# Running sums of the two depthwise convolutions moved from SBUF to PSUM, with the pool product's outputs moved to other banks

A Trainium2 kernel in raw Bass, reviewed for correctness before it was run.

## The reference

~~~python
import jax, jax.numpy as jnp
from jax import lax
import numpy as np
D_MODEL = 1024
BATCH = 1
SEQ = 256
DEPTH = 2
DEC_BATCH = 8
DEC_SEQ = 8
PAST_LEN = 2048
PAGE_SIZE = 128
PLE_DIM = 256
W_POOL = 512
POOL_WINDOWS = (2, 4, 8, 16)
N_POOL_GROUPS = 4
POOL_GROUP = W_POOL // N_POOL_GROUPS
POOL_BUF = max(POOL_WINDOWS) - 1
W_SCONV = 512
SCONV_K = 3
W_CCONV = 512
CCONV_K = 31
D_FF = 2816
N_BRANCH = 3
IN_COLS = W_POOL + 3 * W_SCONV + 2 * W_CCONV + N_BRANCH * D_MODEL
EPS = 1e-6
kernel_name = "hybrid_pool_shortconv_conformer_decoder_step"
def rmsnorm(x, g):
    xf = x.astype(jnp.float32)
    y = xf * lax.rsqrt(jnp.mean(xf * xf, axis=-1, keepdims=True) + EPS)
    return (y * g.astype(jnp.float32)).astype(x.dtype)
def layernorm(x, g, b):
    xf = x.astype(jnp.float32)
    mu = jnp.mean(xf, axis=-1, keepdims=True)
    xc = xf - mu
    y = xc * lax.rsqrt(jnp.mean(xc * xc, axis=-1, keepdims=True) + EPS)
    return (y * g.astype(jnp.float32) + b.astype(jnp.float32)).astype(x.dtype)
def swiglu(x, wg, wu, wd):
    return (jax.nn.silu(x @ wg) * (x @ wu)) @ wd
def causal_dwconv(buf, x, w):
    xp = jnp.concatenate([buf.astype(x.dtype), x], axis=1)
    c = x.shape[-1]
    out = lax.conv_general_dilated(xp, w[:, None, :].astype(x.dtype), window_strides=(1,), padding='VALID',
                                   dimension_numbers=('NWC', 'WIO', 'NWC'), feature_group_count=c)
    k = w.shape[0]
    return out, xp[:, xp.shape[1] - (k - 1):]
def pool_mixer(buf, a, pos0, pool_w, pool_scale):
    n, l, _ = a.shape
    ap = jnp.concatenate([buf.astype(a.dtype), a], axis=1)
    cs = jnp.pad(jnp.cumsum(ap.astype(jnp.float32), axis=1), ((0, 0), (1, 0), (0, 0)))
    pos = pos0 + jnp.arange(l)
    means = []
    for gi, w in enumerate(POOL_WINDOWS):
        sl = slice(gi * POOL_GROUP, (gi + 1) * POOL_GROUP)
        s = cs[:, POOL_BUF + 1:POOL_BUF + 1 + l, sl] - cs[:, POOL_BUF + 1 - w:POOL_BUF + 1 - w + l, sl]
        cnt = jnp.minimum(w, pos + 1).astype(jnp.float32)
        means.append(s / cnt[None, :, None])
    m = (jnp.concatenate(means, axis=-1) - a.astype(jnp.float32)).astype(a.dtype)
    m = m.reshape(n, l, N_POOL_GROUPS, POOL_GROUP)
    y = jnp.einsum('blgc,gcd->blgd', m, pool_w).reshape(n, l, W_POOL)
    return y * pool_scale, ap[:, ap.shape[1] - POOL_BUF:]
def mixer(u, bpool, bsc, bcf, pos0, P, i):
    n, l, _ = u.shape
    z = u @ P['w_in'][i]
    o = 0
    a = z[..., o:o + W_POOL]; o += W_POOL
    v = z[..., o:o + W_SCONV]; o += W_SCONV
    bg = z[..., o:o + W_SCONV]; o += W_SCONV
    cg = z[..., o:o + W_SCONV]; o += W_SCONV
    ga = z[..., o:o + W_CCONV]; o += W_CCONV
    gg = z[..., o:o + W_CCONV]; o += W_CCONV
    gates = jax.nn.sigmoid(z[..., o:].reshape(n, l, N_BRANCH, D_MODEL))
    ya, nb_pool = pool_mixer(bpool, a, pos0, P['pool_w'][i], P['pool_scale'][i])
    cv, nb_sc = causal_dwconv(bsc, cg * v, P['sc_conv'][i])
    yb = bg * cv
    glu = ga * jax.nn.sigmoid(gg)
    cc, nb_cf = causal_dwconv(bcf, glu, P['cf_conv'][i])
    yc = jax.nn.silu(layernorm(cc + P['cf_conv_b'][i], P['cf_ln_g'][i], P['cf_ln_b'][i]))
    m = (gates[:, :, 0] * (ya @ P['w_pool_out'][i])
         + gates[:, :, 1] * (yb @ P['w_sc_out'][i])
         + gates[:, :, 2] * (yc @ P['w_cf_out'][i]))
    return m @ P['w_o'][i], nb_pool, nb_sc, nb_cf
def trunk(x, p, bpool, bsc, bcf, pos0, P):
    h = x
    npool, nsc, ncf = [], [], []
    for i in range(DEPTH):
        f = swiglu(rmsnorm(h, P['g_f1_pre'][i]), P['w_f1_gate'][i], P['w_f1_up'][i], P['w_f1_down'][i])
        h = h + 0.5 * rmsnorm(f, P['g_f1_post'][i])
        mo, a1, a2, a3 = mixer(rmsnorm(h, P['g_mix_pre'][i]), bpool[i], bsc[i], bcf[i], pos0, P, i)
        h = h + rmsnorm(mo, P['g_mix_post'][i])
        f = swiglu(rmsnorm(h, P['g_f2_pre'][i]), P['w_f2_gate'][i], P['w_f2_up'][i], P['w_f2_down'][i])
        h = h + 0.5 * rmsnorm(f, P['g_f2_post'][i])
        gate = jax.nn.sigmoid(rmsnorm(h, P['g_ple_pre'][i]) @ P['w_ple_gate'][i])
        h = h + rmsnorm((p[i] @ P['w_ple_proj'][i]) * gate, P['g_ple_post'][i])
        npool.append(a1); nsc.append(a2); ncf.append(a3)
    return rmsnorm(h, P['g_final']), jnp.stack(npool), jnp.stack(nsc), jnp.stack(ncf)
def setup_inputs(seed: int = 0) -> dict:
    key = jax.random.key(seed)
    ks = iter(jax.random.split(key, 64))
    f32 = jnp.float32
    def nrm(shape, scale=1.0):
        return jax.random.normal(next(ks), shape, f32) * scale
    def gain(shape):
        return 1.0 + 0.05 * jax.random.normal(next(ks), shape, f32)
    d = {}
    d['x_prompt'] = nrm((BATCH, SEQ, D_MODEL))
    d['x_sample'] = nrm((DEC_BATCH, DEC_SEQ, D_MODEL))
    d['p_prompt'] = nrm((DEPTH, BATCH, SEQ, PLE_DIM))
    d['p_sample'] = nrm((DEPTH, DEC_BATCH, DEC_SEQ, PLE_DIM))
    d['state_pool'] = nrm((DEPTH, DEC_BATCH, POOL_BUF, W_POOL))
    d['state_sconv'] = nrm((DEPTH, DEC_BATCH, SCONV_K - 1, W_SCONV))
    d['state_cconv'] = nrm((DEPTH, DEC_BATCH, CCONV_K - 1, W_CCONV), 0.5)
    d['g_f1_pre'] = gain((DEPTH, D_MODEL))
    d['w_f1_gate'] = nrm((DEPTH, D_MODEL, D_FF), D_MODEL ** -0.5)
    d['w_f1_up'] = nrm((DEPTH, D_MODEL, D_FF), D_MODEL ** -0.5)
    d['w_f1_down'] = nrm((DEPTH, D_FF, D_MODEL), D_FF ** -0.5)
    d['g_f1_post'] = gain((DEPTH, D_MODEL))
    d['g_mix_pre'] = gain((DEPTH, D_MODEL))
    d['w_in'] = nrm((DEPTH, D_MODEL, IN_COLS), D_MODEL ** -0.5)
    d['pool_w'] = nrm((DEPTH, N_POOL_GROUPS, POOL_GROUP, POOL_GROUP), POOL_GROUP ** -0.5)
    d['pool_scale'] = gain((DEPTH, W_POOL))
    d['w_pool_out'] = nrm((DEPTH, W_POOL, D_MODEL), W_POOL ** -0.5)
    d['sc_conv'] = nrm((DEPTH, SCONV_K, W_SCONV), SCONV_K ** -0.5)
    d['w_sc_out'] = nrm((DEPTH, W_SCONV, D_MODEL), W_SCONV ** -0.5)
    d['cf_conv'] = nrm((DEPTH, CCONV_K, W_CCONV), CCONV_K ** -0.5)
    d['cf_conv_b'] = nrm((DEPTH, W_CCONV), 0.01)
    d['cf_ln_g'] = gain((DEPTH, W_CCONV))
    d['cf_ln_b'] = nrm((DEPTH, W_CCONV), 0.01)
    d['w_cf_out'] = nrm((DEPTH, W_CCONV, D_MODEL), W_CCONV ** -0.5)
    d['w_o'] = nrm((DEPTH, D_MODEL, D_MODEL), D_MODEL ** -0.5)
    d['g_mix_post'] = gain((DEPTH, D_MODEL))
    d['g_f2_pre'] = gain((DEPTH, D_MODEL))
    d['w_f2_gate'] = nrm((DEPTH, D_MODEL, D_FF), D_MODEL ** -0.5)
    d['w_f2_up'] = nrm((DEPTH, D_MODEL, D_FF), D_MODEL ** -0.5)
    d['w_f2_down'] = nrm((DEPTH, D_FF, D_MODEL), D_FF ** -0.5)
    d['g_f2_post'] = gain((DEPTH, D_MODEL))
    d['g_ple_pre'] = gain((DEPTH, D_MODEL))
    d['w_ple_gate'] = nrm((DEPTH, D_MODEL, D_MODEL), D_MODEL ** -0.5)
    d['w_ple_proj'] = nrm((DEPTH, PLE_DIM, D_MODEL), PLE_DIM ** -0.5)
    d['g_ple_post'] = gain((DEPTH, D_MODEL))
    d['g_final'] = gain((D_MODEL,))
    return d
def reference(x_prompt, x_sample, p_prompt, p_sample, state_pool, state_sconv, state_cconv,
              g_f1_pre, w_f1_gate, w_f1_up, w_f1_down, g_f1_post,
              g_mix_pre, w_in, pool_w, pool_scale, w_pool_out, sc_conv, w_sc_out,
              cf_conv, cf_conv_b, cf_ln_g, cf_ln_b, w_cf_out, w_o, g_mix_post,
              g_f2_pre, w_f2_gate, w_f2_up, w_f2_down, g_f2_post,
              g_ple_pre, w_ple_gate, w_ple_proj, g_ple_post, g_final):
    P = dict(g_f1_pre=g_f1_pre, w_f1_gate=w_f1_gate, w_f1_up=w_f1_up, w_f1_down=w_f1_down, g_f1_post=g_f1_post,
             g_mix_pre=g_mix_pre, w_in=w_in, pool_w=pool_w, pool_scale=pool_scale, w_pool_out=w_pool_out,
             sc_conv=sc_conv, w_sc_out=w_sc_out, cf_conv=cf_conv, cf_conv_b=cf_conv_b, cf_ln_g=cf_ln_g,
             cf_ln_b=cf_ln_b, w_cf_out=w_cf_out, w_o=w_o, g_mix_post=g_mix_post,
             g_f2_pre=g_f2_pre, w_f2_gate=w_f2_gate, w_f2_up=w_f2_up, w_f2_down=w_f2_down, g_f2_post=g_f2_post,
             g_ple_pre=g_ple_pre, w_ple_gate=w_ple_gate, w_ple_proj=w_ple_proj, g_ple_post=g_ple_post,
             g_final=g_final)
    dt = x_prompt.dtype
    zp = jnp.zeros((DEPTH, BATCH, POOL_BUF, W_POOL), dt)
    zs = jnp.zeros((DEPTH, BATCH, SCONV_K - 1, W_SCONV), dt)
    zc = jnp.zeros((DEPTH, BATCH, CCONV_K - 1, W_CCONV), dt)
    y_prompt, npool_p, nsc_p, ncf_p = trunk(x_prompt, p_prompt, zp, zs, zc, 0, P)
    y_sample, npool_s, nsc_s, ncf_s = trunk(x_sample, p_sample, state_pool, state_sconv, state_cconv, PAST_LEN, P)
    return (y_prompt, y_sample, npool_p, nsc_p, ncf_p, npool_s, nsc_s, ncf_s)
_drawn_inputs = setup_inputs
def setup_inputs(seed=0):
    import zlib
    import numpy as np
    out = dict(_drawn_inputs(seed))
    spreads = {}
    factors = {'cf_conv_b': 7.31,
     'cf_ln_g': 2.829,
     'cf_ln_b': 27.532,
     'g_f2_post': 3.034,
     'g_ple_pre': 4.13,
     'pool_scale': 2.955}
    for name, (base, spread) in spreads.items():
        noise = np.random.default_rng([zlib.crc32(name.encode()), seed]).standard_normal(out[name].shape)
        drawn = base * np.exp(spread * noise) if base else spread * noise
        out[name] = __import__('jax').numpy.asarray(drawn.astype(out[name].dtype))
    for name, factor in factors.items():
        out[name] = (out[name] * factor).astype(out[name].dtype)
    return out
~~~

## The kernel before

This version passed the check below.

Parts that the change does not touch are left out, as marked.

~~~python
from contextlib import ExitStack
import concourse.bass as bass
from concourse import mybir
F32 = mybir.dt.float32
F32R = mybir.dt.float32r
ALU = mybir.AluOpType
ACT = mybir.ActivationFunctionType
P = 128
DEPTH = 2
D = 1024
DFF = 2816
W = 512
PLE = 256
SEQ, NSEQ, SLEN = 256, 8, 8
T = SEQ + NSEQ * SLEN
TPAD = 384
DT, FT, WT, PT = D // P, DFF // P, W // P, PLE // P
EPS = 1e-6
CK, SK, WMAX = 31, 3, 16
CH, SH, AH = CK - 1, SK - 1, WMAX - 1
def padded(h):
    return h + SEQ + NSEQ * (h + SLEN)
PHASES = [("f1_up", FT // 2, DT), ("f1_dn", DT // 2, FT // 2),
# ... lines 24 to 28 left out
PAIRS = {n: p for n, p, _ in PHASES}
HALF = {n: t * P for n, _, t in PHASES}
PAIR0 = {n: sum(p for _, p, _ in PHASES[:i]) for i, (n, _, _) in enumerate(PHASES)}
NPAIR = sum(PAIRS.values())
NHALF = 4 * NPAIR
HMAX = max(HALF.values())
_MOVED = [("f1_up", 4 * PAIRS["f1_up"]), ("glu", 8), ("short", 8), ("pool", 4), ("bgate", 4),
# ... lines 36 to 38 left out
NMOVED = sum(k for _, k in _MOVED)
_SQ = [("post1", DT), ("pre1", DT), ("ln", WT), ("post2", DT), ("pre2", DT),
       ("post3", DT), ("pre3", DT), ("post4", DT), ("pre4", DT)]
SQ0 = {n: sum(k for _, k in _SQ[:i]) for i, (n, _) in enumerate(_SQ)}
NSQ = sum(k for _, k in _SQ)
STAT = {n: i for i, (n, _) in enumerate(_SQ)}
NSTAT = len(_SQ)
X0 = {"b1": 0, "m": DT, "b2": 2 * DT, "b3": 3 * DT, "b4": 4 * DT}
NX = 5 * DT
XH0 = {"b1": 0, "m": DT - 1, "b2": 2 * DT - 1, "b3": 3 * DT - 2, "b4": 4 * DT - 3}
NXH = 5 * DT - 4
SIG0 = {"f1": 0, "glu": FT, "gate0": FT + WT, "gate1": FT + WT + DT, "gate2": FT + WT + 2 * DT,
        "f2": FT + WT + 3 * DT, "pg": 2 * FT + WT + 3 * DT}
NSIG = 2 * FT + WT + 4 * DT
TAPS = [(k, t) for k in range(CK) for t in (0, 1)]
TAPS[12:12] = [(0, 3)]
TAPS += [(k, 2) for k in range(CK)]
TAP_AT = {u: i for i, u in enumerate(TAPS)}
NTAP = 2 * len(TAPS)
RING3 = 4
_COLS = [("g_f1_post", DT), ("g_mix_pre", DT), ("g_mix_post", DT), ("g_f2_pre", DT), ("g_f2_post", DT),
         ("g_ple_pre", DT), ("g_ple_post", DT), ("g_next", DT), ("pool_scale", WT), ("cf_conv_b", WT),
         ("cf_ln_g", WT), ("cf_ln_b", WT), ("sc_conv", SK * WT), ("cf_conv", CK * WT)]
COL = {n: sum(k for _, k in _COLS[:i]) for i, (n, _) in enumerate(_COLS)}
NCOL = sum(k for _, k in _COLS)
FIRST_G = DEPTH * NCOL
COUNTS = FIRST_G + DT
NPAR = COUNTS + WT * AH
HISTORY = [WT * NSEQ * k for k in (CH, SH, AH)]
STATES = [WT * (NSEQ + 1) * k for k in (CH, SH, AH)]
def trunk(nc, x, par, side, early, w_proj, streams, y, states):
    with ExitStack() as ctx:
        def sb(name, cols, dt=F32, where=ctx):
            return where.enter_context(nc.sbuf_tensor(name, [P, *cols], dt))
        def sem(name):
            return ctx.enter_context(nc.semaphore(name))
# ... lines 75 to 101 left out
        with ExitStack() as ffn:
            mid_hi = sb("mid_hi", [FT, T], F32R, ffn)
            mid_lo = sb("mid_lo", [FT, T], F32R, ffn)
        cbuf = sb("cbuf", [WT, padded(CH)])
        sbuf = sb("sbuf", [WT, padded(SH)])
        abuf = sb("abuf", [WT, padded(AH)])
        bg = sb("bg", [WT, T])
        cc = sb("cc", [WT, T])
        y0_hi = sb("y0_hi", [WT, T], F32R)
        y0_lo = sb("y0_lo", [WT, T], F32R)
        y1_hi = sb("y1_hi", [WT, T], F32R)
        y1_lo = sb("y1_lo", [WT, T], F32R)
        win = sb("win", [2, padded(AH)])
        pmf = sb("pmf", [T])
        gate = sb("gate", [DT, T])
        ps = ctx.enter_context(nc.psum_tensor("ps", [P, 8, 512], F32))
        STATB = 7
        bc = ps[:, STATB, 64:64 + T]
        FIRST_BANKS = (4, 5, 6, 3)
        PROJ = DT * PT * P
        proj_raw = gate[:, :, :].rearrange("p k t -> p (k t)")[:, 0:PROJ]
        proj_hi = x_hi[:, :, :].rearrange("p k t -> p (k t)")[:, 0:PROJ]
        proj_lo = x_lo[:, :, :].rearrange("p k t -> p (k t)")[:, 0:PROJ]
        PROJ_BANKS = (4, 5, 6, 3, 2, 0, 1, 3)
        PROJ_DVE = 3
        POOLW_BANKS = (4, 5, 6, 0)
        loaded = sem("loaded")
        loaded_rest = sem("loaded_rest")
        raw_in = [sem("raw_in0"), sem("raw_in1")]
        early_in = sem("early_in")
        side_in = sem("side_in")
        const_ready = sem("const_ready")
        w_hi = sem("w_hi")
        w_lo = sem("w_lo")
        halves_done = sem("halves_done")
        moved = sem("moved")
        squared = sem("squared")
        f_out = sem("f_out")
        summed = sem("summed")
        stat_full = sem("stat_full")
        root_ready = sem("root_ready")
        rinv_ready = sem("rinv_ready")
        bc_full = sem("bc_full")
        rb_ready = sem("rb_ready")
        par_ready = sem("par_ready")
        step_t = sem("step_t")
        h_ready = sem("h_ready")
        xhi_ready = sem("xhi_ready")
        x0_hi = sem("x0_hi")
        proj_in = sem("proj_in")
# ... lines 152 to 216 left out
        def pad_sample(t, hist_rows, at, n=SLEN):
            return t[:, hist_rows + SEQ:].rearrange("p (s w) -> p s w", w=hist_rows + SLEN)[:, :, at:at + n]
        def part(i, buf, hist_rows, tile, at):
            row = buf[:, tile, :]
            return pad_sample(row, hist_rows, at) if i else pad_prompt(row, hist_rows, at)
        def tok(i, row):
            return sample(row) if i else prompt(row)
        STEP = [ga[:, 0, :], ga[:, 1, :], gb[:, 0, :], gb[:, 1, :]]
        CHASE_SQ = [sg[:, i, :] for i in range(RING3)] + [sq[:, i, :] for i in range(2)]
# ... lines 226 to 263 left out
        def _(pe):
            WARM_SUM, WARM_X = 4, 9
# ... lines 266 to 343 left out
            def narrow(L, ph, kt, rhs_hi, rhs_lo):
                for j in range(4):
                    wait_half(L, ph, 0, j)
                    for c in range(2):
                        q = 2 * j + c
                        pe.wait_ge(moved, v_moved(L, ph, q) - 4)
                        for k in range(kt):
                            mm = products(ps[:, q % 4, 0:T], j, k * 2 * P + c * P, rhs_hi[:, k, :], rhs_lo[:, k, :],
                                          k == 0, k == kt - 1)
                    mm.then_inc(halves_done, 1)
            pe.wait_ge(const_ready, 6)
            with pe.Fori(0, DEPTH) as L:
                first_pair(L, "f1_up", L * NX, None)
                pair_of_x(L, "f1_up", 1, v_moved(L, "f1_up", 4), banks_free=True)
                with pe.Fori(2, PAIRS["f1_up"]) as i:
                    pair_of_x(L, "f1_up", i, v_moved(L, "f1_up", 4 * i))
                down(L, "f1_dn", v_moved(L, "f1_up", 4 * PAIRS["f1_up"] - 3), 0, 0)
                keep_warm(WARM_SUM)
                sums(L, "post1")
                spread(L, "post1")
                keep_warm(WARM_X)
                first_pair(L, "glu", v_x(L, "b1", -1), "pre1")
                pair_of_x(L, "glu", 1, v_moved(L, "glu", 4), banks_free=True)
                for ph in ("short", "pool", "bgate", "gate0"):
                    for i in range(PAIRS[ph]):
                        pair_of_x(L, ph, i, v_moved(L, ph, 4 * i))
                pe.wait_ge(yb_ready, L * WT + WT)
                narrow(L, "out0", WT, y0_hi, y0_lo)
                pair_of_x(L, "gate1", 0, v_moved(L, "gate1", 0))
                def pool_products(L, _):
                    pe.wait_ge(pw_split, L * 2 + 4)
                    for g in range(WT):
                        pe.wait_ge(pm_ready, L * WT + g + 1)
                        if g == 3:
                            pe.wait_ge(moved, v_moved(L, "gate1", 4))
                        out = ps[:, POOLW_BANKS[g], 0:T]
                        whi, wlo = pw_hi[:, g * P:(g + 1) * P], pw_lo[:, g * P:(g + 1) * P]
                        pe.matmul(out, whi, y1_hi[:, g, :], start=True, stop=False)
                        pe.matmul(out, whi, y1_lo[:, g, :], start=False, stop=False)
                        pe.matmul(out, wlo, y1_hi[:, g, :], start=False, stop=True).then_inc(poolw_done, 1)
                pair_of_x(L, "gate1", 1, v_moved(L, "gate1", 4), {1: pool_products})
                pe.wait_ge(moved, v_moved(L, "poolw", WT - 1))
                narrow(L, "out1", WT, y0_hi, y0_lo)
                pe.wait_ge(ln_sum, L * (WT - 1) + WT - 1)
                pe.matmul(bc, meanw[:, :], pmf[:, :], start=True, stop=True).then_inc(ln_mean, 1)
                pair_of_x(L, "gate2", 0, v_moved(L, "gate2", 0), {2: sums, 3: spread}, "ln")
                pair_of_x(L, "gate2", 1, v_moved(L, "gate2", 4))
                pe.wait_ge(yc_even, L * 2 + 2)
                pe.wait_ge(yc_odd, L * 2 + 2)
                narrow(L, "out2", WT, y1_hi, y1_lo)
                pair_of_x(L, "wo", 0, v_moved(L, "out2", 8), xl=v_x(L, "m", -1))
                for j in range(4):
                    wait_half(L, "wo", 1, j)
                    pe.wait_ge(f_out, v_f(L, 1, j))
                    for k in range(DT):
                        mm = products(ps[:, j, 0:T], j, k * P, x_hi[:, k, :], x_lo[:, k, :], k == 0, k == DT - 1)
                    mm.then_inc(halves_done, 1)
                keep_warm(WARM_SUM)
                sums(L, "post2")
                spread(L, "post2")
# ... lines 404 to 440 left out
        def _(act):
            def split(L, ph, pair, j):
# ... lines 443 to 445 left out
                n = HALF[ph]
                act.activation(w_hi_sb[:, j, 0:n], raw[:, j, 0:n], ACT.Copy).then_inc(w_hi, 1)
            def square(src, L, name, m, par):
                act.wait_ge(summed, v_sq(L, name, m - 2))
                act.activation(sq[:, par, :], src, ACT.Square).then_inc(squared, 1)
            def finish_root(L, name):
# ... lines 452 to 454 left out
                e = eps[:, 1:2] if twice == 4.0 else eps[:, 0:1]
                act.activation(root[:, :], ps[:, STATB, 0:3], ACT.Sqrt, bias=e, scale=twice / width).then_inc(root_ready, 1)
            def keep_rb(L, name):
                act.wait_ge(bc_full, v_stat(L, name))
                act.activation(rb[:, :], bc, ACT.Copy).then_inc(rb_ready, 1)
            def output(src, L, name, m, par, gain):
                square(src, L, name, m, par)
                act.activation(f[:, bass.ds(m, 1), :] if not isinstance(m, int) else f[:, m, :], src, ACT.Copy,
                               scale=cur[:, bass.ds(COL[gain] + m, 1)] if not isinstance(m, int)
                               else cur[:, COL[gain] + m:COL[gain] + m + 1]).then_inc(f_out, 1)
            def last_output(src, L, name, m, par, gain, nxt):
                square(src, L, name, m, par)
# ... lines 467 to 471 left out
                if name == "post4":
                    split(*nxt, 2)
                    split(*nxt, 3)
                act.activation(f[:, m, :], src, ACT.Copy, scale=cur[:, COL[gain] + m:COL[gain] + m + 1]).then_inc(f_out, 1)
            def keep_product(L, q):
                act.wait_ge(proj_done, L * DT + q + 1)
                act.activation(gate[:, q, :], ps[:, PROJ_BANKS[q], 0:T], ACT.Copy).then_inc(proj_act, 1)
            def chase(L, n, pre, gain):
                if n == 2:
                    keep_product(L, 3)
                    keep_product(L, 4)
                for m in range(1, DT + 1):
                    if m < DT:
# ... lines 485 to 487 left out
                        act.activation(x_hi[:, m, :], h[:, m, :], ACT.Copy,
                                       scale=cur[:, COL[gain] + m:COL[gain] + m + 1]).then_inc(xhi_ready, 1)
                    else:
                        act.wait_ge(h_ready, L * 4 * DT + n * DT + m)
# ... lines 492 to 520 left out
            def ffn(L, up, dn, after, name, gain):
                up_step(L, up, up, 1, 0, split_from=2)
                if up == "f1_up":
                    act.wait_ge(early_in, L * 16 + 16)
                    act.activation(p_hi[:, :], p_raw, ACT.Copy).then_inc(pw_hi_ready, 1)
                    act.activation(pw_hi[:, :], pw_raw, ACT.Copy).then_inc(pw_hi_ready, 1)
                with act.Fori(2, PAIRS[up]) as i:
                    up_step(L, up, up, i, i - 1)
                up_step(L, up, dn, 0, PAIRS[up] - 1)
                if up == "f2_up":
                    act.wait_ge(proj_in, L * 16 + 16)
                    act.wait_ge(halves_done, v_half(L, up, PAIRS[up] - 1, 3) + 4)
                    act.activation(proj_hi, proj_raw, ACT.Copy).then_inc(proj_hi_ready, 1)
                act.preload_act_table(ACT.Sqrt)
                with act.Fori(1, PAIRS[dn]) as i:
# ... lines 536 to 538 left out
            def product3(L):
# ... lines 540 to 545 left out
                if k > RING3:
                    act.wait_ge(tap3, L * (CK - 1) + k - RING3)
                c = COL["cf_conv"] + k * WT + 3
                for i in range(2):
# ... lines 550 to 570 left out
            with act.Fori(0, DEPTH) as L:
# ... lines 572 to 582 left out
                            act.wait_ge(moved, v_moved(L, "glu", 4 * pair + j))
                            act.activation(sg[:, j // 2, :], gb[:, j // 2, :], ACT.Sigmoid).then_inc(sig, 1)
                for nxt in (("short", 1), ("pool", 0), ("bgate", 0), ("gate0", 0)):
                    for j in range(4):
                        split(L, *nxt, j)
                        product3(L)
                gates(L, "gate0", "gate0", "gate0", 0, "gate0", 1)
                for j in range(4):
                    split(L, "out0", 0, j)
                    sigmoid(gate[:, 4 + j, :], ga[:, j % 2, :], L, "gate0", 4 + j)
                    product3(L)
                for j in range(4):
                    split(L, "gate1", 0, j)
                    product3(L)
                for j in range(4):
                    split(L, "gate1", 1, j)
                    sigmoid(gate[:, j, :], ga[:, j % 2, :], L, "gate1", j)
                    product3(L)
                for j in range(4):
                    split(L, "out1", 0, j)
                    sigmoid(gate[:, 4 + j, :], ga[:, j % 2, :], L, *(("gate1", 4 + j) if j < 2 else ("gate1b", j - 2)))
                    if j == 1:
                        for g in range(WT):
                            act.wait_ge(poolw_done, L * WT + g + 1)
                            act.activation(y0_hi[:, g, :], ps[:, POOLW_BANKS[g], 0:T], ACT.Copy,
                                           scale=cur[:, COL["pool_scale"] + g:COL["pool_scale"] + g + 1]).then_inc(ya_hi, 1)
                for j in range(4):
                    split(L, "gate2", 0, j)
                for j in range(4):
                    split(L, "gate2", 1, j)
                    if j < 2:
                        for t in (2 * j, 2 * j + 1):
                            act.wait_ge(ln_step, L * 3 * WT + t + 1)
                            square(cc[:, t, :], L, "ln", t, t % 2)
                    sigmoid(gate[:, j, :], ga[:, j % 2, :], L, "gate2", j)
                    if j == 2:
                        act.preload_act_table(ACT.Sqrt)
                        finish_root(L, "ln")
                        act.preload_act_table(ACT.Sigmoid)
                for t in range(WT):
                    act.wait_ge(ln_step, L * 3 * WT + WT + t + 1)
                    act.activation(sg[:, t, :], cc[:, t, :], ACT.Sigmoid,
                                   scale=cur[:, COL["cf_ln_g"] + t:COL["cf_ln_g"] + t + 1],
                                   bias=cur[:, COL["cf_ln_b"] + t:COL["cf_ln_b"] + t + 1]).then_inc(ln_sig, 1)
                for j in range(4):
                    split(L, "out2", 0, j)
                    sigmoid(gate[:, 4 + j, :], ga[:, j % 2, :], L, "gate2", 4 + j)
                    if j < 2:
                        for t in (j, j + 2):
                            act.wait_ge((silu_even, silu_odd)[j], L * 2 + t // 2 + 1)
                            act.activation(y1_hi[:, t, :], cc[:, t, :], ACT.Copy).then_inc(yc_hi, 1)
                for j in range(4):
                    if j < 3:
                        split(L, "wo", 0, j)
                    for m in (2 * j, 2 * j + 1):
                        act.wait_ge(added, L * 2 * DT + DT + m + 1)
                        act.activation(x_hi[:, m, :], f[:, m, :], ACT.Copy).then_inc(xhi_ready, 1)
                act.preload_act_table(ACT.Sqrt)
                split(L, "wo", 0, 3)
# ... lines 642 to 679 left out
        def _(dve):
# ... lines 681 to 685 left out
            def add_square(L, name, m, par, src=None):
# ... lines 687 to 691 left out
                else:
                    dve.wait_ge(summed, v_sq(L, name, m - 1))
                    dve.tensor_tensor(ssq[:, 0:T], ssq[:, 0:T], src, ALU.add).then_inc(summed, 1)
            def invert(L, name):
                dve.wait_ge(root_ready, v_stat(L, name))
                dve.reciprocal(rinv[:, :], root[:, :]).then_inc(rinv_ready, 1)
            def keep_product(L, q):
                dve.wait_ge(proj_done, L * DT + q + 1)
                dve.tensor_copy(gate[:, q, :], ps[:, PROJ_BANKS[q], 0:T]).then_inc(proj_dve, 1)
            EARLY_ADDS = 5
            def boundary(L, n, b, post, pre, gain, nxt):
                g = COL[gain]
                def step(i):
                    if i >= len(STEP):
                        dve.wait_ge(h_ready, L * 4 * DT + n * DT + i - len(STEP) + 1)
                    if i == DT - 1:
                        dve.wait_ge(f_out, v_f(L, n, i))
                    dve.tensor_tensor(STEP[i % len(STEP)], f[:, i, :], bc, ALU.mult).then_inc(step_t, 1)
                def x_low(m):
                    if m == 0:
# ... lines 712 to 714 left out
                    dve.scalar_tensor_tensor(x_lo[:, m, :], h[:, m, :], cur[:, g + m:g + m + 1],
                                             x_hi[:, m, :].bitcast(F32), ALU.mult, ALU.subtract).then_inc(x_ready, 1)
                if n == 2:
                    keep_product(L, 0)
# ... lines 719 to 725 left out
                dve.wait_ge(step_t, L * 4 * DT + n * DT + 1)
                dve.tensor_tensor(h[:, 0, :], h[:, 0, :], STEP[0], ALU.add).then_inc(h_ready, 1)
                step(1)
                dve.wait_ge(h_ready, L * 4 * DT + n * DT + 1)
                if n == 2:
                    dve.wait_ge(proj_done, x_over_proj(L, 0))
                dve.tensor_scalar(x_hi[:, 0, :], h[:, 0, :], cur[:, g:g + 1], None, ALU.mult).then_inc(x0_hi, 1)
                x_low(0)
                step(2)
# ... lines 735 to 751 left out
            def move(out, bank):
                dve.tensor_tensor(out, ps[:, bank, 0:T], rb[:, :], ALU.mult).then_inc(moved, 1)
            def up_step(L, ph, which, nxt, pair, prev_pair, banks, split_from=0):
                for j in range(4):
# ... lines 756 to 777 left out
                if up == "f2_up":
                    dve.wait_ge(proj_hi_ready, L + 1)
                    dve.tensor_tensor(proj_lo, proj_raw, proj_hi.bitcast(F32), ALU.subtract).then_inc(proj_split, 1)
                down_step(L, dn, 1, 0, name)
                with dve.Fori(2, PAIRS[dn]) as i:
                    down_step(L, dn, i, i - 1, name)
                down_step(L, after, 0, PAIRS[dn] - 1, name, last=True)
            def gate_step(L, ph, group, pair, nxt, sname, m0, banks=range(4), taps=(), short=False):
                for j in range(4):
                    dve.wait_ge(halves_done, v_half(L, ph, pair, j) + 4)
                    dve.wait_ge(sig, v_sig(L, sname, m0 + j - 2))
                    move(ga[:, j % 2, :], banks[j])
                    split(L, *nxt, j)
                    if short:
                        short_gate(L, j)
                    if j < len(taps):
                        long_taps(L, taps[j])
            todo = iter(TAPS)
            def long_taps(L, n):
                for _ in range(n):
                    k, t = next(todo)
                    c = COL["cf_conv"] + k * WT + t
                    if k == 0:
                        dve.wait_ge(glu_ready, L * WT + t + 1)
                    for i in range(2):
                        src, dst = part(i, cbuf, CH, t, k), tok(i, cc[:, t, :])
                        if k == 0:
                            b = COL["cf_conv_b"] + t
                            dve.tensor_scalar(dst, src, cur[:, c:c + 1], cur[:, b:b + 1], ALU.mult, ALU.add).then_inc(tap, 1)
                        else:
                            dve.wait_ge(tap, L * NTAP + 2 * TAP_AT[k - 1, t] + i + 1)
                            dve.scalar_tensor_tensor(dst, src, cur[:, c:c + 1], dst, ALU.mult, ALU.add).then_inc(tap, 1)
            NC3 = (2 * SK + 1) * WT
            def short_conv(L, t):
                dve.wait_ge(cv_ready, L * WT + t + 1)
                for k in range(SK):
                    c = COL["sc_conv"] + k * WT + t
                    for i in range(2):
                        src, dst = part(i, sbuf, SH, t, k), tok(i, f[:, t, :])
                        if k == 0:
                            dve.tensor_scalar(dst, src, cur[:, c:c + 1], None, ALU.mult).then_inc(c3, 1)
                        else:
                            dve.wait_ge(c3, L * NC3 + 2 * SK * t + 2 * (k - 1) + i + 1)
                            dve.scalar_tensor_tensor(dst, src, cur[:, c:c + 1], dst, ALU.mult, ALU.add).then_inc(c3, 1)
            def short_gate(L, t):
                dve.wait_ge(c3, L * NC3 + 2 * SK * (t + 1))
                dve.wait_ge(moved, v_moved(L, "bgate", t))
                dve.tensor_tensor(f[:, t, :], f[:, t, :], bg[:, t, :], ALU.mult).then_inc(c3, 1)
            dve.memset(ssq[:, T:TPAD], 0.0).then_inc(w_lo, 4)
            dve.memset(ones[:, :], 1.0).then_inc(moved, 4)
            dve.memset(meanw[:, :], 1.0 / W).then_inc(const_ready, 1)
            dve.memset(eps[:, 0:1], EPS).then_inc(const_ready, 1)
            dve.memset(eps[:, 1:2], 4 * EPS).then_inc(const_ready, 1)
            for m in range(DT):
                if m == 0:
                    dve.wait_ge(loaded, 32)
                if m == DT // 2:
                    for j in range(4):
                        split(0, "f1_up", 0, j)
                    dve.wait_ge(loaded_rest, 16)
                dve.wait_ge(xhi_ready, m + 1)
                dve.scalar_tensor_tensor(x_lo[:, m, :], h[:, m, :], pars[:, FIRST_G + m:FIRST_G + m + 1],
                                         x_hi[:, m, :].bitcast(F32), ALU.mult, ALU.subtract).then_inc(x_ready, 1)
                add_square(0, None, m, m % 2)
            with dve.Fori(0, DEPTH) as L:
                dve.wait_ge(x_ready, L * NX + DT)
                dve.tensor_copy(cur[:, :], pars[:, bass.ds(L * NCOL, NCOL)]).then_inc(par_ready, 1)
                dve.wait_ge(par_ready, L + 1)
                keep_norm(L, 0, None, "f1_up")
# ... lines 847 to 861 left out
                for j in range(4):
                    dve.wait_ge(halves_done, v_half(L, "pool", 0, j) + 4)
                    dve.tensor_tensor(part(0, abuf, AH, j, AH), prompt(ps[:, j, 0:T]), prompt(rb), ALU.mult)
                    dve.tensor_tensor(part(1, abuf, AH, j, AH), sample(ps[:, j, 0:T]), sample(rb), ALU.mult).then_inc(moved, 1)
                    split(L, "bgate", 0, j)
                    long_taps(L, 3)
                for j in range(4):
                    dve.wait_ge(halves_done, v_half(L, "bgate", 0, j) + 4)
                    move(bg[:, j, :], j)
                    split(L, "gate0", 0, j)
                    short_conv(L, j)
                    long_taps(L, 1)
                gate_step(L, "gate0", "gate0", 0, ("gate0", 1), "gate0", 0, taps=(2, 1, 2, 1), short=True)
                gate_step(L, "gate0", "gate0", 1, ("out0", 0), "gate0", 4, taps=(2, 2, 2, 2))
                dve.wait_ge(yb_ready, L * WT + WT)
                for j in range(4):
                    dve.wait_ge(halves_done, v_half(L, "out0", 0, j) + 4)
                    for m in (2 * j, 2 * j + 1):
                        dve.wait_ge(sig, v_sig(L, "gate0", m))
                        dve.tensor_tensor(f[:, m, :], ps[:, m % 4, 0:T], gate[:, m, :], ALU.mult).then_inc(moved, 1)
                    split(L, "gate1", 0, j)
                    long_taps(L, 2)
                gate_step(L, "gate1", "gate1", 0, ("gate1", 1), "gate1", 0, taps=(3, 3, 2, 1))
                for j in range(4):
                    dve.wait_ge(halves_done, v_half(L, "gate1", 1, j) + 4)
                    dve.wait_ge(sig, v_sig(L, "gate1", 4 + j - 2))
                    move(ga[:, j % 2, :], j)
                    split(L, "out1", 0, j)
                    if j == 1:
                        for g in range(WT):
                            dve.wait_ge(ya_hi, L * WT + g + 1)
                            c = COL["pool_scale"] + g
                            dve.scalar_tensor_tensor(y0_lo[:, g, :], ps[:, POOLW_BANKS[g], 0:T], cur[:, c:c + 1],
                                                     y0_hi[:, g, :].bitcast(F32), ALU.mult, ALU.subtract).then_inc(moved, 1)
                    long_taps(L, (4, 3, 3, 3)[j])
                def add_branch(b, nxt, xlo):
                    for j in range(4):
                        if xlo and j:
                            x_of_sum(2 * j - 2)
                            x_of_sum(2 * j - 1)
                        dve.wait_ge(halves_done, v_half(L, f"out{b}", 0, j) + 4)
                        for m in (2 * j, 2 * j + 1):
                            dve.wait_ge(sig, v_sig(L, f"gate{b}", m))
                            n = (b - 1) * DT + m
                            if n >= 2:
                                dve.wait_ge(added, L * 2 * DT + n - 1)
                            dve.tensor_tensor(gb[:, m % 2, :], ps[:, m % 4, 0:T], gate[:, m, :], ALU.mult).then_inc(moved, 1)
                        if xlo and j == 3:
                            x_of_sum(DT - 2)
                            x_of_sum(DT - 1)
                        split(L, *nxt, j)
                def x_of_sum(m):
                    dve.wait_ge(xhi_ready, v_xhi(L, "m", m))
                    dve.tensor_tensor(x_lo[:, m, :], f[:, m, :], x_hi[:, m, :].bitcast(F32), ALU.subtract).then_inc(x_ready, 1)
                add_branch(1, ("gate2", 0), False)
                dve.wait_ge(ln_mean, L + 1)
                for t in range(WT):
                    dve.tensor_tensor(cc[:, t, :], cc[:, t, :], bc, ALU.subtract).then_inc(ln_step, 1)
                for j in range(4):
                    if j == 3:
# ... lines 922 to 930 left out
                for t in range(WT):
                    dve.tensor_tensor(cc[:, t, :], cc[:, t, :], bc, ALU.mult).then_inc(ln_step, 1)
                for t in range(WT):
                    dve.wait_ge(ln_sig, L * WT + t + 1)
                    g, b = COL["cf_ln_g"] + t, COL["cf_ln_b"] + t
                    dve.tensor_scalar(cc[:, t, :], cc[:, t, :], cur[:, g:g + 1], cur[:, b:b + 1], ALU.mult, ALU.add).then_inc(ln_step, 1)
                for t in (0, 2):
                    dve.wait_ge(ln_step, L * 3 * WT + 2 * WT + t + 1)
                    dve.tensor_tensor(cc[:, t, :], cc[:, t, :], sg[:, t, :], ALU.mult).then_inc(silu_even, 1)
                for j in range(4):
                    dve.wait_ge(halves_done, v_half(L, "gate2", 1, j) + 4)
# ... lines 942 to 944 left out
                    if j == 0:
                        for t in (0, 2):
                            dve.wait_ge(yc_hi, L * WT + t // 2 + 1)
                            dve.tensor_tensor(y1_lo[:, t, :], cc[:, t, :], y1_hi[:, t, :].bitcast(F32), ALU.subtract).then_inc(yc_even, 1)
                add_branch(2, ("wo", 0), True)
                for pair, nxt in ((0, ("wo", 1)), (1, ("f2_up", 0))):
# ... lines 951 to 959 left out
                def embed(m):
                    dve.wait_ge(sig, v_sig(L, "pg", m))
                    dve.tensor_tensor(gate[:, m, :], gate[:, m, :], sg[:, m % RING3, :], ALU.mult).then_inc(ple_out, 1)
                for m in range(DT):
                    pair, j = divmod(m, 4)
# ... lines 965 to 980 left out
            for m in range(DT):
                c = COL["g_next"] + m
                dve.scalar_tensor_tensor(f[:, m, :], h[:, m, :], cur[:, c:c + 1], rb[:, :], ALU.mult, ALU.mult).then_inc(y_ready, 1)
        @block.gpsimd
        def _(pool):
# ... lines 986 to 988 left out
            def update_h(L, n):
                for m in range(1, DT):
                    pool.wait_ge(step_t, L * 4 * DT + n * DT + m + 1)
                    pool.tensor_tensor(h[:, m, :], h[:, m, :], STEP[m % len(STEP)], ALU.add).then_inc(h_ready, 1)
            def hidden(L, ph, which, pair):
                for g in range(2):
                    m = 2 * pair + g
                    n = (L * 2 * FT + which * FT + m) * 3
                    pool.wait_ge(moved, v_moved(L, ph, 4 * pair + 2 * g + 1))
                    pool.tensor_tensor(gb[:, g, :], ga[:, g, :], gb[:, g, :], ALU.mult).then_inc(swi, 1)
                    pool.wait_ge(swi, n + 1)
                    pool.wait_ge(sig, v_sig(L, "f1" if which == 0 else "f2", m))
                    pool.tensor_tensor(gb[:, g, :], gb[:, g, :], sg[:, g, :], ALU.mult).then_inc(swi, 1)
                    wait_alone(swi, n + 2)
                    hi, lo = mid_hi[:, bass.ds(m, 1), :], mid_lo[:, bass.ds(m, 1), :]
# ... lines 1004 to 1006 left out
            NPS = sum(g + 1 + 3 + 1 + 1 for g in range(WT))
            steps = [sum(k + 1 + 5 for k in range(g)) for g in range(WT)]
            tap_of_3 = iter(range(1, CK))
            def add3(L, n=1):
                for _ in range(n):
                    k = next(tap_of_3)
                    pool.wait_ge(prod3, L * (CK - 1) + k)
                    if k == 1:
                        pool.wait_ge(tap, L * NTAP + 2 * TAP_AT[0, 3] + 2)
                    else:
                        pool.wait_ge(tap3, L * (CK - 1) + k - 1)
                    pool.tensor_tensor(cc[:, 3, :], cc[:, 3, :], sg[:, k % RING3, :], ALU.add).then_inc(tap3, 1)
            def pooling(L, g):
                n = L * NPS + steps[g]
# ... lines 1021 to 1023 left out
                for k in range(g + 1):
                    a, d = 2 * (1 << k) - 1, 1 << k
                    dst = win[:, k % 2, :]
                    pool.tensor_tensor(dst[:, a:wide], src[:, a:wide], src[:, a - d:wide - d], ALU.add).then_inc(pstep, 1)
                    s += 1
                    if k:
# ... lines 1030 to 1032 left out
                c = COUNTS + g * AH
                pool.tensor_tensor(src[:, AH:AH + w - 1], src[:, AH:AH + w - 1], pars[:, c:c + w - 1], ALU.mult).then_inc(pstep, 1)
                s += 1
                wait_alone(pstep, n + s)
                pool.tensor_scalar(src[:, AH:wide], src[:, AH:wide], 1.0 / w, None, ALU.mult).then_inc(pstep, 1)
                s += 1
                pool.wait_ge(pstep, n + s)
# ... lines 1040 to 1061 left out
            with pool.Fori(0, DEPTH) as L:
# ... lines 1063 to 1092 left out
                for t in range(WT):
                    wait_alone(c3, L * (2 * SK + 1) * WT + 2 * SK * WT + t + 1)
                    pool.tensor_copy(y0_hi[:, t, :], f[:, t, :]).then_inc(yb_step, 1)
                    pool.wait_ge(yb_step, L * WT + t + 1)
                    pool.tensor_tensor(y0_lo[:, t, :], f[:, t, :], y0_hi[:, t, :].bitcast(F32), ALU.subtract).then_inc(yb_ready, 1)
                    add3(L)
                pooling(L, 3)
# ... lines 1100 to 1113 left out
                def add_branch(b):
                    for m in range(DT):
                        pool.wait_ge(moved, v_moved(L, f"out{b}", m))
                        if b == 2:
                            pool.wait_ge(added, L * 2 * DT + m + 1)
                        pool.tensor_tensor(f[:, m, :], f[:, m, :], gb[:, m % 2, :], ALU.add).then_inc(added, 1)
                for t in range(1, WT):
                    if t == 1:
                        pool.wait_ge(tap, (L + 1) * NTAP)
                        pool.wait_ge(tap3, (L + 1) * (CK - 1))
                    else:
                        pool.wait_ge(ln_sum, L * (WT - 1) + t - 1)
                    pool.tensor_tensor(pmf[:, :], cc[:, 0, :] if t == 1 else pmf[:, :], cc[:, t, :], ALU.add).then_inc(ln_sum, 1)
                add_branch(1)
                for t in (1, 3):
                    pool.wait_ge(ln_step, L * 3 * WT + 2 * WT + t + 1)
                    pool.tensor_tensor(cc[:, t, :], cc[:, t, :], sg[:, t, :], ALU.mult).then_inc(silu_odd, 1)
                for t in (1, 3):
                    pool.wait_ge(yc_hi, L * WT + 2 + t // 2 + 1)
                    pool.tensor_tensor(y1_lo[:, t, :], cc[:, t, :], y1_hi[:, t, :].bitcast(F32), ALU.subtract).then_inc(yc_odd, 1)
                add_branch(2)
                update_h(L, 1)
# ... lines 1136 to 1207 left out
def kernel(**inputs):
# ... lines 1209 to 1213 left out
    a = {n: nc.dram_tensor(n, v.shape, F32, kind="ExternalInput").ap() for n, v in arrays.items()}
    y = nc.dram_tensor("out_y", (P, DT * T), F32, kind="ExternalOutput").ap()
    states = nc.dram_tensor("out_states", (DEPTH, P, sum(STATES)), F32, kind="ExternalOutput").ap()
# ... lines 1217 to 1232 left out
~~~

## The change

The VectorE taps of the long and the short convolution keep their running sums in idle PSUM banks instead of `cc` and `f`, and only the last tap writes the SBUF row. A middle tap then has one SBUF tensor input instead of two, which keeps VectorE off the read interface it shares with GpSimd while GpSimd is busy with pooling and tile 3's adds. Tiles 0 and 2 of the long convolution share bank 4, tile 1 uses bank 5 and the short convolution uses bank 6. The pool products move to banks 5, 6, the broadcast area of bank 7 and bank 0, so that bank 4 stays with tile 2.

~~~diff
--- before.py
+++ after.py
@@ -123,9 +123,11 @@
         proj_hi = x_hi[:, :, :].rearrange("p k t -> p (k t)")[:, 0:PROJ]
         proj_lo = x_lo[:, :, :].rearrange("p k t -> p (k t)")[:, 0:PROJ]
         PROJ_BANKS = (4, 5, 6, 3, 2, 0, 1, 3)
         PROJ_DVE = 3
-        POOLW_BANKS = (4, 5, 6, 0)
+        POOLW_OUT = (ps[:, 5, 0:T], ps[:, 6, 0:T], bc, ps[:, 0, 0:T])
+        LONG_SUM = (ps[:, 4, 0:T], ps[:, 5, 0:T], ps[:, 4, 0:T])
+        SHORT_SUM = ps[:, 6, 0:T]
         loaded = sem("loaded")
         loaded_rest = sem("loaded_rest")
         raw_in = [sem("raw_in0"), sem("raw_in1")]
         early_in = sem("early_in")
@@ -375,9 +377,9 @@
                     for g in range(WT):
                         pe.wait_ge(pm_ready, L * WT + g + 1)
                         if g == 3:
                             pe.wait_ge(moved, v_moved(L, "gate1", 4))
-                        out = ps[:, POOLW_BANKS[g], 0:T]
+                        out = POOLW_OUT[g]
                         whi, wlo = pw_hi[:, g * P:(g + 1) * P], pw_lo[:, g * P:(g + 1) * P]
                         pe.matmul(out, whi, y1_hi[:, g, :], start=True, stop=False)
                         pe.matmul(out, whi, y1_lo[:, g, :], start=False, stop=False)
                         pe.matmul(out, wlo, y1_hi[:, g, :], start=False, stop=True).then_inc(poolw_done, 1)
@@ -603,9 +605,9 @@
                     sigmoid(gate[:, 4 + j, :], ga[:, j % 2, :], L, *(("gate1", 4 + j) if j < 2 else ("gate1b", j - 2)))
                     if j == 1:
                         for g in range(WT):
                             act.wait_ge(poolw_done, L * WT + g + 1)
-                            act.activation(y0_hi[:, g, :], ps[:, POOLW_BANKS[g], 0:T], ACT.Copy,
+                            act.activation(y0_hi[:, g, :], POOLW_OUT[g], ACT.Copy,
                                            scale=cur[:, COL["pool_scale"] + g:COL["pool_scale"] + g + 1]).then_inc(ya_hi, 1)
                 for j in range(4):
                     split(L, "gate2", 0, j)
                 for j in range(4):
@@ -798,28 +800,32 @@
                     k, t = next(todo)
                     c = COL["cf_conv"] + k * WT + t
                     if k == 0:
                         dve.wait_ge(glu_ready, L * WT + t + 1)
+                    row = cc[:, t, :]
                     for i in range(2):
-                        src, dst = part(i, cbuf, CH, t, k), tok(i, cc[:, t, :])
+                        src = part(i, cbuf, CH, t, k)
+                        before = tok(i, row if t == 3 else LONG_SUM[t])
+                        dst = tok(i, row) if k == CK - 1 else before
                         if k == 0:
                             b = COL["cf_conv_b"] + t
                             dve.tensor_scalar(dst, src, cur[:, c:c + 1], cur[:, b:b + 1], ALU.mult, ALU.add).then_inc(tap, 1)
                         else:
                             dve.wait_ge(tap, L * NTAP + 2 * TAP_AT[k - 1, t] + i + 1)
-                            dve.scalar_tensor_tensor(dst, src, cur[:, c:c + 1], dst, ALU.mult, ALU.add).then_inc(tap, 1)
+                            dve.scalar_tensor_tensor(dst, src, cur[:, c:c + 1], before, ALU.mult, ALU.add).then_inc(tap, 1)
             NC3 = (2 * SK + 1) * WT
             def short_conv(L, t):
                 dve.wait_ge(cv_ready, L * WT + t + 1)
                 for k in range(SK):
                     c = COL["sc_conv"] + k * WT + t
                     for i in range(2):
-                        src, dst = part(i, sbuf, SH, t, k), tok(i, f[:, t, :])
+                        src, before = part(i, sbuf, SH, t, k), tok(i, SHORT_SUM)
+                        dst = tok(i, f[:, t, :]) if k == SK - 1 else before
                         if k == 0:
                             dve.tensor_scalar(dst, src, cur[:, c:c + 1], None, ALU.mult).then_inc(c3, 1)
                         else:
                             dve.wait_ge(c3, L * NC3 + 2 * SK * t + 2 * (k - 1) + i + 1)
-                            dve.scalar_tensor_tensor(dst, src, cur[:, c:c + 1], dst, ALU.mult, ALU.add).then_inc(c3, 1)
+                            dve.scalar_tensor_tensor(dst, src, cur[:, c:c + 1], before, ALU.mult, ALU.add).then_inc(c3, 1)
             def short_gate(L, t):
                 dve.wait_ge(c3, L * NC3 + 2 * SK * (t + 1))
                 dve.wait_ge(moved, v_moved(L, "bgate", t))
                 dve.tensor_tensor(f[:, t, :], f[:, t, :], bg[:, t, :], ALU.mult).then_inc(c3, 1)
@@ -890,9 +896,9 @@
                     if j == 1:
                         for g in range(WT):
                             dve.wait_ge(ya_hi, L * WT + g + 1)
                             c = COL["pool_scale"] + g
-                            dve.scalar_tensor_tensor(y0_lo[:, g, :], ps[:, POOLW_BANKS[g], 0:T], cur[:, c:c + 1],
+                            dve.scalar_tensor_tensor(y0_lo[:, g, :], POOLW_OUT[g], cur[:, c:c + 1],
                                                      y0_hi[:, g, :].bitcast(F32), ALU.mult, ALU.subtract).then_inc(moved, 1)
                     long_taps(L, (4, 3, 3, 3)[j])
                 def add_branch(b, nxt, xlo):
                     for j in range(4):
~~~

## The check

The check is the build for the chip, then a run in the instruction-level simulator with its race detector on. The run must end, and the outputs must be finite and agree with the reference within bounds. The ways it can end:

A. it passes
B. a data race: two accesses to the same memory (SBUF, PSUM or DRAM) that nothing orders, a PSUM bank conflict among them
C. a semaphore race: a wait that different increments can meet, or an increment or clear that is not ordered with a wait and can change what the wait sees
D. deadlock or hang: instructions wait on each other for ever, whether the build finds the cycle, the simulator stops, or the run times out
E. NaN or inf turns up in an output or on the way
F. wrong values: finite, but they differ from the reference by more than the check allows
G. a read of memory that was never written or still holds another tile's data, or an access out of bounds
H. the build refuses the kernel: no space, an operand or instruction that the hardware rules do not allow, or a check of the builder such as low-precision accumulation
I. the chip stops the program with an error

## The review, before the run

**Tap schedule.** `TAPS` has 94 entries. The visible `long_taps` calls make 12 (pool) + 4 (bgate) + 6 + 8 (gate0) + 8 (out0) + 9 + 13 (gate1) = 60. The other 34 must therefore fall before the pool phase, because `ln_sum` waits for `(L + 1) * NTAP`. Entry (30,0) is index 61, (30,1) is 62 and (0,2) is 63. Indices 56 to 63 run in gate0 pair 1, with 62 and 63 at j = 3. Tiles 0 and 1 are thus finished before any gate1 split.

**Bank 4.** Glu's first pair uses `FIRST_BANKS`, and VectorE moves that result out before `glu_ready` allows tap (0,0). Until the next `first_pair`, TensorE uses banks 0-3 (`q % 4`, `j`), the pool outputs and bank 7. Tile 2 owns bank 4 through gate1 pair 1, and `POOLW_OUT` no longer contains that bank. The later f2_up write follows `ln_sum`, which follows all taps. Safe.

**Bank 5.** Tile 1 last reads it at index 62. `pool_products` runs inside gate1 pair 1, after TensorE has waited for splits that VectorE issues in gate1 pair 0. That is later in VectorE order, so `w_lo` covers the read. Safe.

**Bank 6.** `SHORT_SUM` is used only in the bgate loop, so the same chain covers pool product 1. Its earlier glu value was moved before `glu_ready`. Safe.

**Bank 7 (`bc`).** ACT copies the pre1 broadcast to `rb` before the glu moves, and TensorE waits on much later values of `moved`. After pool product 2, ACT reads, then VectorE reads after `ya_hi`. TensorE waits `v_moved(L, "poolw", WT - 1)` before out1 and the mean matmul. The whole-bank clear from `start=True` hits only consumed statistics in columns 0:3, and the 320 columns from 64 fit the bank. Safe.

**Bank 0.** The g = 3 wait on `v_moved(L, "gate1", 4)` is unchanged.

**Bank conflicts.** ACT and VectorE walk the pool outputs one g apart, in distinct banks 5, 6, 7, 0. VectorE's taps on bank 4 meet no other engine.

**Read after write.** Every tap k > 0 still waits for the same half of tap k-1 (`tap`, `c3`). Each instruction still increments once, so `NTAP` = 188 and `NC3` = 28 hold, and GpSimd's waits are unaffected. The last tap writes `cc` or `f` before its final increment. GpSimd never reads the PSUM sums.

**Tile 3.** `tok(i, row if t == 3 else LONG_SUM[t])` keeps tile 3 in `cc[:, 3, :]`, where `add3` expects it. `LONG_SUM` needs only three entries.

**Operand rules.** The PSUM page of the Trainium skill allows a VectorE instruction one tensor input from PSUM and wants 4-byte writes. Each VectorE tap with k > 0 has `src` in SBUF, `before` in PSUM, a pointer scalar in SBUF and an fp32 output. The views match those already used on `ps` rows.

**Numerics and first reads.** The sum is fp32 in the same order as before. k = 0 overwrites both halves, so nothing stale is read. No matmul accumulates onto a VectorE value, because the pool products begin with `start=True`.

**Least trusted place.** A bank is reused by VectorE after its own read, with no semaphore. Index 61 reads bank 4 and its increments bring `tap` to 124 in the layer. Index 62 waits only for 121 and 122, and index 63 overwrites bank 4 after only a `glu_ready` wait. Likewise `short_conv(t + 1)` at k = 0 overwrites bank 6 after k = 2 of tile t read it. The earlier writes are complete, since the last tap waited for them, so only write-after-read on one in-order engine remains. Other VectorE instructions lie between the two. VectorE handles instructions in order, so the old values should be consumed first. A detector that demands a completion wait even here would report it. The wait on `x_ready` before `cur` is rewritten shows that such care was taken once.

Chances: A 73%, B 18%, C 1%, D 1%, E 1%, F 2%, G 1%, H 2%, I 1%.

Forecast: A

## The result

The version failed with a data race.

~~~text
RaceCondition: Single-core race (core 0)
WRITE(ps) without proper synchronization with prior op READ(ps) which is DVE instruction #312, but this WRITE is only synchronized with DVE instructions through #311.
Prior Instruction I-6942 : DVE TensorScalarPtr wait:S[c3]>=R[DVE_tmp_6939] out=[dt.float32@f_set:[[2560, 128], [1, 256]]] in=[dt.float32@sbuf_set+2:[[1352, 128], [1, 256]], dt.float32@cur_set+88:[[216, 128], [1, 1]], dt.float32@ps_set+3072:[[4096, 128], [1, 256]]] op0=AluOpType.mult reverse0=False op1=AluOpType.add reverse1=False apply_transpose=False is_tensor_scalar_addr=False is_scalar_tensor_tensor=True is_tensor_tensor_scan=False negate_second_output=False  update:S[c3]++1
Current Instruction I-6962 : DVE TensorScalarPtr wait:S[cv_ready]>=R[DVE_tmp_6431] out=[dt.float32@ps_set+3072:[[4096, 128], [1, 256]]] in=[dt.float32@sbuf_set+338:[[1352, 128], [1, 256]], dt.float32@cur_set+81:[[216, 128], [1, 1]]] op0=AluOpType.mult reverse0=False op1=AluOpType.bypass reverse1=False apply_transpose=False is_tensor_scalar_addr=False is_scalar_tensor_tensor=False is_tensor_tensor_scan=False negate_second_output=False  update:S[c3]++1
~~~

## The repair

A later version passed the same check. Against the failing version:

~~~diff
--- before.py
+++ after.py
@@ -802,31 +802,35 @@
                     if k == 0:
                         dve.wait_ge(glu_ready, L * WT + t + 1)
                     row = cc[:, t, :]
                     for i in range(2):
                         src = part(i, cbuf, CH, t, k)
                         before = tok(i, row if t == 3 else LONG_SUM[t])
                         dst = tok(i, row) if k == CK - 1 else before
                         if k == 0:
                             b = COL["cf_conv_b"] + t
+                            if t == 2:
+                                dve.wait_ge(tap, L * NTAP + 2 * TAP_AT[CK - 1, 0] + i + 1)
                             dve.tensor_scalar(dst, src, cur[:, c:c + 1], cur[:, b:b + 1], ALU.mult, ALU.add).then_inc(tap, 1)
                         else:
                             dve.wait_ge(tap, L * NTAP + 2 * TAP_AT[k - 1, t] + i + 1)
                             dve.scalar_tensor_tensor(dst, src, cur[:, c:c + 1], before, ALU.mult, ALU.add).then_inc(tap, 1)
             NC3 = (2 * SK + 1) * WT
             def short_conv(L, t):
                 dve.wait_ge(cv_ready, L * WT + t + 1)
                 for k in range(SK):
                     c = COL["sc_conv"] + k * WT + t
                     for i in range(2):
                         src, before = part(i, sbuf, SH, t, k), tok(i, SHORT_SUM)
                         dst = tok(i, f[:, t, :]) if k == SK - 1 else before
                         if k == 0:
+                            if t:
+                                dve.wait_ge(c3, L * NC3 + 2 * SK * (t - 1) + 2 * (SK - 1) + i + 1)
                             dve.tensor_scalar(dst, src, cur[:, c:c + 1], None, ALU.mult).then_inc(c3, 1)
                         else:
                             dve.wait_ge(c3, L * NC3 + 2 * SK * t + 2 * (k - 1) + i + 1)
                             dve.scalar_tensor_tensor(dst, src, cur[:, c:c + 1], before, ALU.mult, ALU.add).then_inc(c3, 1)
             def short_gate(L, t):
                 dve.wait_ge(c3, L * NC3 + 2 * SK * (t + 1))
                 dve.wait_ge(moved, v_moved(L, "bgate", t))
                 dve.tensor_tensor(f[:, t, :], f[:, t, :], bg[:, t, :], ALU.mult).then_inc(c3, 1)
             dve.memset(ssq[:, T:TPAD], 0.0).then_inc(w_lo, 4)
~~~

## Which parts matter

Each of these was run through the same check:

- only the part of the repair at lines 811 to 811 (from `dve.tensor_scalar(dst, src, cur[:, c:c + 1], cur[:, b:b + 1], ALU.mult`) of the failing version: failed with a data race, as before
- only the part of the repair at lines 824 to 824 (from `dve.tensor_scalar(dst, src, cur[:, c:c + 1], None, ALU.mult).then_inc(`) of the failing version: failed with a data race, as before

## Why

**Fault.** The change gives all four tiles of the short convolution one accumulator, `SHORT_SUM = ps[:, 6, 0:T]`, and gives tiles 0 and 2 of the long convolution one accumulator, `ps[:, 4, 0:T]` in `LONG_SUM`. The first tap of the next tile overwrites a region that the last tap of the previous tile read. No VectorE wait before that write covers that last tap. Previously each tile accumulated in its own row, `f[:, t, :]` or `cc[:, t, :]`, so no such hand-over existed.

**Reading the message.** A bank holds 512 fp32 columns, so `ps_set+3072` is bank 6. A row of `sbuf` is 2 + 256 + 8 × 10 = 338 elements, and `COL["sc_conv"]` is 80.
- The prior instruction reads `sbuf_set+2` and `cur_set+88` and writes `f_set` at offset 0. That is t = 0, k = 2, first half (256 columns).
- The current instruction reads `sbuf_set+338` and `cur_set+81` and writes bank 6. That is t = 1, k = 0, first half.

**Counts.** Within a layer, `short_conv(L, 0)` raises `c3` by 6: k = 0 brings 1 and 2, k = 1 brings 3 and 4, k = 2 brings 5 and 6. The two k = 2 instructions wait for 3 and 4. The largest `c3` value VectorE has waited for is therefore 4, set by k = 1, second half. That instruction is issued directly before k = 2, first half. This fits "only synchronized with DVE instructions through #311" against the read at #312, if the tool numbers one per arithmetic instruction. The write of t = 1, k = 0 waits only for `cv_ready`, as its printed wait shows.

**The second place.** `TAP_AT[30, 0]` is 61, so the last tap of tile 0 brings `tap` to 123 and 124 in the layer. Index 62, tap (30, 1), waits for 121 and 122. Index 63, tap (0, 2), waits only for `glu_ready` and overwrites bank 4.

**The repair.** The `if t:` wait in `short_conv` asks for 6(t − 1) + 4 + i + 1. For t = 1 that is 5 and 6, exactly the increments of the two readers. The `if t == 2:` wait asks for 2 × 61 + i + 1, that is 123 and 124. The `short_gate` increments of `c3` come only after the bgate loop, so they cannot meet the first wait early. Both waits name earlier instructions of the same engine, so they add no cycle.

Each part alone still failed with a data race, so both are needed. The messages of those two runs are not shown. That each stopped at the hand-over left open is inferred from the counts.

The waits order the write after the completed read, so they cure what the tool reports and do more than hide it. The moved pool outputs in `POOLW_OUT`, the choice of `before` and `dst`, and the tile 3 path stand unchanged in the passing version, so none of them had to be altered.

The message does not name the trip of `L`, but counted one per arithmetic instruction #312 falls in the first.

## On a chip

Probably only the checker objects: the writer and the reader are on VectorE, which the TensorE page of the Trainium skill describes as strict FIFO, and other VectorE instructions (the second half of the last tap, a `move`) lie between them. That page and the VectorE page, whose measured hazard is a read after a write, do not measure a write after a read, and no chip run is shown, so harm is unlikely but not excluded.

## The review in hindsight

The review found both hand-overs. Under "Least trusted place" it computed 124 against 121 and 122 for bank 4, and it said that `short_conv(t + 1)` at k = 0 overwrites bank 6 after k = 2 of tile t read it. It then forecast A, with B at 18%.

The step that went wrong is "VectorE handles instructions in order, so the old values should be consumed first." That is an argument about the engine, while the check runs a race detector. The review even wrote "A detector that demands a completion wait even here would report it", but did not let that decide.

The code leaned the other way. Every VectorE tap with k > 0 waits on `tap` or `c3` for its own engine's previous tap of that tile. The review itself cited a same-engine wait for a write after a read: `dve.wait_ge(x_ready, L * NX + DT)` before `cur` is rewritten. The former rows per tile needed no such wait at the change of tile, so the old version's pass was no evidence that the detector tolerates one missing there. With the missing increment counted and no line closing it, B should have been the forecast.

The findings on banks 5, 6 and 7 for the pool products, the operand rules and tile 3 are not contradicted: the repaired version keeps those lines and passed.

## What to carry to other kernels

When a change folds per-tile buffers into one shared accumulator, look at the change of tile: the first write of the next tile needs a wait that covers the last read of the previous one, or an explicit drain between them. The waits of an accumulation chain reach only the step before the last, because the last step waits for its predecessor and nothing in the chain waits for it.

This race detector asks for that wait or drain even when reader and writer are both on the in-order VectorE. Compare the highest semaphore value the engine has waited for with the value the last reader sets, and check every shared buffer: repairing one of the two here still failed.
